# A change to a kernel

A Trainium2 kernel in Tile. Each change is traced through the code before it is run; then its result is given, and at the end why.

## The inputs

From the reference program:

~~~python
D_MODEL = 1024
BATCH = 1
SEQ = 256
DEPTH = 2
N_MIXERS = 2
M_EXPAND = 2
M_D_INNER = M_EXPAND * D_MODEL
M_HEAD_DIM = 64
M_HEADS = M_D_INNER // M_HEAD_DIM
M_GROUPS = 8
M_HPG = M_HEADS // M_GROUPS
M_STATE = 128
M_CONV = 4
M_CHUNK = 128
M_CONV_DIM = M_D_INNER + 2 * M_GROUPS * M_STATE
M_IN_DIM = M_D_INNER + M_CONV_DIM + M_HEADS
M_NORM_GROUP = M_D_INNER // M_GROUPS
A_HEADS = D_MODEL // 128
A_HEAD_DIM = D_MODEL // A_HEADS // 2
A_V_DIM = 2 * A_HEAD_DIM
A_QK_DIM = A_HEADS * 2 * A_HEAD_DIM
A_QBLOCK = 128
FFN_DIM = ((8 * D_MODEL // 3 + 255) // 256) * 256
N_EXPERTS = 8
TOP_K = 2
EXPERT_DIM = 7 * D_MODEL // 2
MOE_BLOCK = 256
EPS = 1e-6
kernel_name = "hybrid_ssd_diffattn_moe_adaln"
~~~

The reference program's inputs, by name, type and shape:

~~~text
x: float32 [1, 256, 1024]
c: float32 [1, 1024]
ada_w0: float32 [1024, 6144]
ada_b0: float32 [6144]
m_w_in: float32 [1024, 6176]
m_conv_w: float32 [4, 4096]
m_conv_b: float32 [4096]
m_dt_bias: float32 [32]
m_a_log: float32 [32]
m_d_skip: float32 [32]
m_norm_g: float32 [2048]
m_w_out: float32 [2048, 1024]
ffn_w_gate: float32 [1024, 2816]
ffn_w_up: float32 [1024, 2816]
ffn_w_down: float32 [2816, 1024]
ada_w1: float32 [1024, 6144]
ada_b1: float32 [6144]
a_w_qkv: float32 [1024, 3072]
a_lam_q1: float32 [64]
a_lam_k1: float32 [64]
a_lam_q2: float32 [64]
a_lam_k2: float32 [64]
a_subln_g: float32 [128]
a_w_o: float32 [1024, 1024]
moe_w_router: float32 [1024, 8]
moe_w_gate: float32 [8, 1024, 3584]
moe_w_up: float32 [8, 1024, 3584]
moe_w_down: float32 [8, 3584, 1024]
final_g: float32 [1024]
~~~

## The kernel

This version passes the check below. Parts that the changes do not touch are left out, as marked.

~~~python
import math
from contextlib import ExitStack
import concourse.bass as bass
import concourse.tile as tile
from concourse import mybir
from concourse._compat import with_exitstack
F32 = mybir.dt.float32
F32R = mybir.dt.float32r
BF = mybir.dt.bfloat16
I32 = mybir.dt.int32
AF = mybir.ActivationFunctionType
OP = mybir.AluOpType
AX = mybir.AxisListType
ET = mybir.EngineType
P = 128
T = 256
D = 1024
KD = D // P
NEG = -1e30
# ... lines 20 to 22 left out
def kernel_body(ctx: ExitStack, tc: tile.TileContext, a, out, stop=None, dbg=None):
    nc = tc.nc
    x_in, c_in = a["x"], a["c"]
    ctx.enter_context(tc.manual_schedule())
# ... lines 27 to 35 stand in the diff
        for s in shape:
            n *= s
        v = t[:, :n]
        if len(shape) == 1:
            return v
        names = "abcd"[:len(shape)]
        pat = "p (" + " ".join(names) + ") -> p " + " ".join(names)
        return v.rearrange(pat, **{names[i]: shape[i] for i in range(len(shape))})
    items = []
    state = {"next": 0, "pop": 0, "turn": 0}
# ... lines 46 to 49 left out
    def gran(u, view):
        items.append(("g", u, view))
    def raw_of(u):
        if u["raw"] is None:
            r = ringp.tile([P, 4096], F32, name="raw", tag="raw", bufs=3)
# ... lines 55 to 58 left out
    def emit_item(i):
        it = items[i]
        if it[0] == "g":
            src = it[2](raw_of(it[1]))
            sh = list(src.shape)
            pool, nb = ringp, 3
            if extra and state["turn"] == 3:
                pool, nb = extra[0], 1
            state["turn"] = (state["turn"] + 1) % 4
            wh = pool.tile([P, 2048], F32R, name="wh", tag="wh", bufs=nb)
            wl = pool.tile([P, 2048], F32R, name="wl", tag="wl", bufs=nb)
            n = sh[1] * sh[2]
            whv = wh[:, :n].rearrange("p (k f) -> p k f", k=sh[1])
            wlv = wl[:, :n].rearrange("p (k f) -> p k f", k=sh[1])
            nc.scalar.activation(whv, src, AF.Copy)
            nc.vector.tensor_sub(wlv, src, whv.bitcast(F32))
# ... lines 75 to 80 stand in the diff
        while state["next"] < len(items) and state["next"] <= i + look:
            n = state["next"]
            if n > i + 1 and items[n][0] == "a" and any(items[m][0] == "a" for m in range(i, n - 1)):
                break
            emit_item(n)
            state["next"] += 1
# ... lines 87 to 89 left out
    def cols_unit(w, c0, n):
        return unit((lambda r: r[:, :KD * n].rearrange("p (k f) -> p k f", k=KD),
                     rows(w, 0, KD)[:, :, c0:c0 + n]))
    def two_cols_unit(w0, c0, w1, c1):
        v0 = lambda r: r[:, :2048].rearrange("p (k f) -> p k f", k=KD)
        v1 = lambda r: r[:, 2048:].rearrange("p (k f) -> p k f", k=KD)
        u = unit((v0, rows(w0, 0, KD)[:, :, c0:c0 + 256]), (v1, rows(w1, 0, KD)[:, :, c1:c1 + 256]))
        gran(u, v0)
        gran(u, v1)
    def colgrans(u):
        for s in range(2):
            gran(u, lambda r, s=s: r.rearrange("p (k f) -> p k f", k=KD)[:, :, s * 256:(s + 1) * 256])
    def kgrans(u):
        for s in range(2):
            gran(u, lambda r, s=s: r.rearrange("p (k f) -> p k f", k=KD)[:, s * 4:s * 4 + 4, :])
    def row_unit(w, r0, n):
        return unit((lambda r: r[:, :n * D].rearrange("p (k f) -> p k f", k=n), rows(w, r0, n)))
# ... lines 107 to 122 stand in the diff
    lamr = const.tile([1, 4, 64], F32, name="lamr")
    for i, n in enumerate(("a_lam_q1", "a_lam_k1", "a_lam_q2", "a_lam_k2")):
        nc.scalar.dma_start(lamr[:, i, :], a[n][None, :])
    ident = const.tile([P, P], F32, name="ident")
    nc.vector.tensor_scalar(ident, jp, 0.0, None, op0=OP.is_equal)
    ones = const.tile([P, P], F32, name="ones")
# ... lines 129 to 145 stand in the diff
        gate[l, 2] = const.tile([P, D], F32, name=f"gate{l}2", tag="gate2")
# ... lines 147 to 176 stand in the diff
    for j in range(4):
        v0 = lambda r: r[:, :2048].rearrange("p (k f) -> p k f", k=KD)
        two_cols_unit(w_in, 4096 + j * 256, w_in, 5120 + j * 256)
        if j:
            items.append(("a", 0, 2 + 2 * j))
        colgrans(cols_unit(w_in, 2048 + j * 512, 512))
        if j:
            items.append(("a", 0, 3 + 2 * j))
# ... lines 185 to 213 left out
    def mm_ws(ps, wh, wl, k, c0, hH, hL, first, last):
        nc.tensor.matmul(ps, wh[:, k, c0:c0 + P], hH, start=first, stop=False)
        nc.tensor.matmul(ps, wh[:, k, c0:c0 + P], hL, start=False, stop=False)
        nc.tensor.matmul(ps, wl[:, k, c0:c0 + P], hH, start=False, stop=last)
    def rms_cols(pool, t, xn):
        st = pool.tile([P, 4], F32, name="st", tag="st", bufs=2)
        nc.scalar.activation(xn, xr[:, t, :], AF.Square, accum_out=st[:, 0:1])
        nc.scalar.preload_act_table_set(LNEXP)
        nc.scalar.activation(st[:, 1:2], st[:, 0:1], AF.Ln, scale=1.0 / D, bias=eps)
        nc.scalar.activation(st[:, 2:3], st[:, 1:2], AF.Exp, scale=-0.5)
        nc.vector.tensor_scalar(st[:, 0:1], st[:, 0:1], 1.0 / D, EPS, op0=OP.mult, op1=OP.add)
        nc.vector.tensor_mul(st[:, 1:2], st[:, 2:3], st[:, 2:3])
        nc.vector.tensor_mul(st[:, 1:2], st[:, 1:2], st[:, 0:1])
        nc.vector.tensor_scalar(st[:, 1:2], st[:, 1:2], -0.5, 1.5, op0=OP.mult, op1=OP.add)
        nc.vector.tensor_mul(st[:, 3:4], st[:, 1:2], st[:, 2:3])
# ... lines 229 to 256 stand in the diff
                s = slice(t * P, (t + 1) * P)
                for half in range(2):
                    nc.tensor.matmul(accs[t][half], yh[:, s], wh[:, i, half * 512:(half + 1) * 512],
                                     start=first and i == 0, stop=False)
                    nc.tensor.matmul(accs[t][half], yh[:, s], wl[:, i, half * 512:(half + 1) * 512],
                                     start=False, stop=False)
                for half in range(2):
                    nc.tensor.matmul(accs[t][half], yl[:, s], wh[:, i, half * 512:(half + 1) * 512],
                                     start=False, stop=last and i == len(ks) - 1)
    def residual(pool, accs, g, t, tag="rtmp", bufs=1):
        for half in range(2):
            s = slice(half * 512, (half + 1) * 512)
            tmp = pool.tile([P, 512], F32, name="rtmp", tag=tag, bufs=bufs)
            nc.vector.tensor_mul(tmp, accs[t][half], g[:, s])
            nc.vector.tensor_add(xr[:, t, s], xr[:, t, s], tmp)
# ... lines 272 to 283 stand in the diff
        nc.vector.tensor_copy(identR, ident[:32, :32])
        cwr = mb.tile([P, P], F32, name="cwr", tag="cb", bufs=2)
        nc.scalar.dma_start(cwr, a["m_conv_w"].rearrange("j (k p) -> (j k) p", p=P))
        taps = mb.tile([P, 4, 32], F32, name="taps")
        ps = bank("T", [4, 32])
        nc.tensor.transpose(ps.rearrange("p j k -> p (j k)"), cwr, ident)
        nc.vector.tensor_copy(taps, ps)
        bc = mb.tile([P, 96], F32, name="bc")
        ps = bank("T")
        nc.tensor.matmul(ps[:, :96], ones[0:1, :], prow, start=True, stop=True)
        nc.vector.tensor_copy(bc, ps[:, :96])
        dcol = mb.tile([P, 16], F32, name="dcol")
        nc.vector.tensor_copy(dcol[0:64, :], bc[0:64, 64:96:2])
        nc.vector.tensor_copy(dcol[64:128, :], bc[64:128, 65:96:2])
        wdt = mb.tile([P, KD, 32], F32, name="wdt", tag="E", bufs=4)
        nc.scalar.dma_start(wdt, rows(w_in, 0, KD)[:, :, 6144:6176])
        wdtH = mb.tile([P, KD, 32], F32R, name="wdtH", tag="E", bufs=4)
# ... lines 301 to 309 stand in the diff
        dec0 = mb.tile([P, 32], F32, name="dec0")
        aH = mb.tile([32, T], F32R, name="aH")
        aL = mb.tile([32, T], F32R, name="aL")
        sm = mb.tile([P, 6, 64], F32, name="sm", tag="xdt", bufs=2)
        dtT = mb.tile([32, T], F32, name="dtT", tag="E", bufs=4)
        def dt_1():
            ps = bank("A")
            for k in range(KD):
                nc.tensor.matmul(ps[:32, :T], wdtH[:, k, :], hH[:, k, :], start=k == 0, stop=False)
                nc.tensor.matmul(ps[:32, :T], wdtH[:, k, :], hL[:, k, :], start=False, stop=False)
                nc.tensor.matmul(ps[:32, :T], wdtL[:, k, :], hH[:, k, :], start=False, stop=k == KD - 1)
            nc.scalar.activation(dtT, ps[:32, :T], AF.Copy)
        def dt_2():
            ps = bank("T", [2, 32])
            for t in range(2):
                nc.tensor.transpose(ps[:, t, :], dtT[:, t * P:(t + 1) * P], ident[:32, :32])
            v, av, e, s, s2, q = (sm[:, i, :] for i in range(6))
            nc.vector.tensor_add(v.rearrange("p (c h) -> p c h", c=2), ps,
                                 bc[:, None, 0:32].to_broadcast([P, 2, 32]))
            nc.vector.scalar_tensor_tensor(av, v, -1.0, v, op0=OP.mult, op1=OP.max)
            nc.scalar.preload_act_table_set(LNEXP)
            nc.scalar.activation(e, av, AF.Exp, scale=-1.0)
            nc.scalar.activation(bc[:, 32:64], bc[:, 32:64], AF.Exp)
            nc.vector.tensor_scalar(s, e, 2.0, None, op0=OP.add)
# ... lines 334 to 343 stand in the diff
            nc.vector.tensor_add(dtf, v, q)
            nc.vector.scalar_tensor_tensor(dta, dt, -1.0, bc[:, None, 32:64].to_broadcast([P, 2, 32]),
                                           op0=OP.mult, op1=OP.mult)
        def dt_3():
# ... lines 348 to 350 left out
            nc.tensor.matmul(ps[:, 2, :], ones, dta[:, 0, :], start=True, stop=True)
            nc.vector.tensor_scalar(nacs, ps[:, 0:2, :], -1.0, None, op0=OP.mult)
            nc.vector.tensor_add(dec0, ps[:, 2, :], nacs[:, 0, :])
            nc.scalar.activation(dec0, dec0, AF.Exp)
# ... lines 355 to 357 left out
            aHv, aLv = (z.rearrange("p (c q) -> p c q", c=2) for z in (aH, aL))
            nc.scalar.activation(aHv, ps[:32], AF.Copy)
# ... lines 360 to 379 left out
        def flush_silu():
# ... lines 381 to 383 left out
        S = {}
        def p1(g, R):
# ... lines 386 to 395 left out
            nc.tensor.transpose(ps[:, :P], BT[g][:, 0:P], ident)
            bt = mb.tile([P, P], F32, name="btok", tag="btok", bufs=2)
            nc.scalar.activation(bt, ps[:, :P], AF.Copy)
            S[g] = dict(xdt=xdt, xdd=xdd, bt=bt, E={}, Cx={})
        def p2(g, R):
            ps = bank("T", [2, P])
            for c in range(2):
                s = slice(c * P, (c + 1) * P)
                nc.tensor.matmul(ps[:, c, :], BT[g][:, s], CT[g][:, s], start=True, stop=True)
            cb = mb.tile([P, 2, P], F32, name="cb", tag="cb", bufs=2)
            nc.scalar.activation(cb, ps, AF.Copy)
            S[g]["cb"] = cb
        def p3(g, R):
            for b in range(2):
                ps = bank(R, [2, 2, P])
                for r in range(2):
# ... lines 412 to 433 stand in the diff
            st = mb.tile([P, T], F32, name="state", tag="state", bufs=1)
            nc.scalar.activation(st, ps, AF.Copy)
# ... lines 436 to 448 stand in the diff
                    for c in range(2):
                        nc.tensor.matmul(o[:, c, :], S[g]["xdt"][:, c, 2 * b + r, :], E[:, r, c], start=True,
                                         stop=c == 0)
                    h = 2 * b + r
                    nc.tensor.matmul(o[:, 1, :], S[g]["st"][:, h * 64:h * 64 + 64], cx[:, r], start=False, stop=True)
                y = y3[:, blk, :]
                nc.vector.scalar_tensor_tensor(y, XS[blk], dcol[:, blk:blk + 1], ps.rearrange("p c q -> p (c q)"),
                                               op0=OP.mult, op1=OP.add)
# ... lines 457 to 459 left out
        def p7(g, R):
            ps = bank("T")[:, :T]
            for b in range(2):
                nc.tensor.matmul(ps, ones, XS[2 * g + b], start=b == 0, stop=b == 1)
            MS[g] = mb.tile([P, T], F32, name="ms", tag="ms", bufs=2)
            nc.scalar.activation(MS[g], ps, AF.Copy)
        def p8(g, R):
            nc.scalar.activation(MS[g], MS[g], AF.Ln, scale=1.0 / 256, bias=eps)
            nc.scalar.activation(MS[g], MS[g], AF.Exp, scale=-0.5)
        def p9(g, R):
            for b in range(2):
                blk = 2 * g + b
                nc.vector.scalar_tensor_tensor(y3[:, blk, :], y3[:, blk, :], pcol[:, 32 + blk:33 + blk], MS[g],
                                               op0=OP.mult, op1=OP.mult)
        def lnexp():
            nc.scalar.preload_act_table_set(LNEXP)
        def run(lst, R):
            for f, *args in lst:
                if args:
                    f(args[0], R)
                else:
                    f()
        for j in range(4):
            g0, g1 = 2 * j - 2, 2 * j - 1
            sched = {}
# ... lines 485 to 495 stand in the diff
            for s, (kind, b) in enumerate(blocks):
                if s % 2 == 0:
                    wh, wl = get()
                in_block(kind, b, wh, wl, (s % 2) * P)
                run(sched.get(s, []), "A")
                if s >= 5 or (j == 0 and s > 3):
# ... lines 502 to 508 stand in the diff
            yl = mb.tile([P, T], F32R, name="yl", tag="yl", bufs=4)
            nc.scalar.activation(yh, y3[:, k, :], AF.Copy)
            nc.vector.tensor_sub(yl, y3[:, k, :], yh.bitcast(F32))
# ... lines 512 to 518 stand in the diff
                5: [(p9, g0), (p9, g1)]}
        split_y(0)
        split_y(1)
        for s in range(8):
            wh, wl = get()
            proj_rows(accs, wh, wl, [Y[2 * s], Y[2 * s + 1]], s == 0, s == 7)
            run(tail.get(s, []), "M")
# ... lines 526 to 528 left out
        for t in range(2):
            residual(mb, accs, gate[0, 2], t, "E", 4)
    if stop == "x0a":
        finish(0)
        return
    lp = ctx.enter_context(tc.tile_pool(name="late", bufs=1))
# ... lines 535 to 542 stand in the diff
                gh, gl = get()
                uh, ul = get()
                for b in range(2):
                    pg, pu = bank("M")[:, :T], bank("T")[:, :T]
                    for ps, wh, wl in ((pg, gh, gl), (pu, uh, ul)):
                        for k in range(KD):
                            mm_ws(ps, wh, wl, k, b * P, hH[:, k, :], hL[:, k, :], k == 0, k == KD - 1)
                    s = fb.tile([P, T], F32, name="s", tag="s", bufs=2)
                    nc.scalar.activation(s, pg, AF.Silu)
                    nc.vector.tensor_mul(s, s, pu)
                    ah = fb.tile([P, T], F32R, name="ah", tag="ah", bufs=6)
                    al = fb.tile([P, T], F32R, name="al", tag="al", bufs=6)
                    nc.scalar.activation(ah, s, AF.Copy)
                    nc.vector.tensor_sub(al, s, ah.bitcast(F32))
                    act[2 * i + b] = (ah, al)
# ... lines 558 to 568 left out
    with tc.tile_pool(name="attn", bufs=1) as ab:
# ... lines 570 to 576 left out
        nc.scalar.activation(l2[:, 0:2], l2[:, 0:2], AF.Exp)
        nc.vector.tensor_sub(l2[:, 2:3], l2[:, 1:2], l2[:, 0:1])
        nc.vector.tensor_scalar(l2[:, 3:4], l2[:, 2:3], -li, None, op0=OP.add)
        ps = bank("T")
        nc.tensor.matmul(ps[:, 0:1], ones[0:1, :], l2[:, 3:4], start=True, stop=True)
        nc.vector.tensor_copy(nlam, ps[:, 0:1])
        nc.vector.tensor_scalar(gsub, pcol[:, 56:57], 1.0 - li, None, op0=OP.mult)
        identb = ab.tile([P, P], BF, name="identb")
        nc.vector.tensor_scalar(identb, jp, 0.0, None, op0=OP.is_equal)
        maskb = ab.tile([P, P], BF, name="maskb")
        nc.vector.tensor_scalar(maskb, jp, 0.0, NEG, op0=OP.is_gt, op1=OP.mult)
        QT = ab.tile([P, 8, T], F32, name="QT")
# ... lines 589 to 595 stand in the diff
            pr = [ab.tile([P, 2, P * (t + 1)], F32, name=f"pr{t}", tag=f"pr{t}", bufs=2) for t in range(2)]
            pss = [bank("A"), bank("A")]
            v = [[pss[j][:, P:3 * P] if t else pss[j][:, :P] for j in range(2)] for t in range(2)]
            for t in (1, 0):
                for j in range(2):
                    s = slice(64 * j, 64 * j + 64)
                    nc.tensor.matmul(v[t][j], QT[s, h, t * P:(t + 1) * P], KT[s, h, :P * (t + 1)],
                                     start=True, stop=False)
                for j in range(2):
                    nc.tensor.matmul(v[t][j][:, t * P:], identb, maskb, start=False, stop=True)
# ... lines 606 to 608 left out
            nc.vector.tensor_scalar(mx[:, 0, :], mx[:, 0, :], -0.125, None, op0=OP.mult)
# ... lines 610 to 654 left out
        sched = {8: [(att_a, 0)], 10: [(att_a, 1)], 11: [(att_b, 0)], 12: [(att_a, 2)], 13: [(att_b, 1)],
# ... lines 656 to 660 left out
        for dst, h0 in ((QT, 0), (KT, 0), (QT, 4), (KT, 4)):
            for q in range(4):
# ... lines 663 to 668 left out
                [f(*z) for f, *z in sched.get(blk, [])]
                blk += 1
            ada_fin(1, 6 + blk // 4 - 1)
        for u in range(2):
            pv = [bank("M"), bank("M")]
            for s in range(2):
                wh, wl = get()
                for t in range(2):
                    for k in range(4):
                        kk = 4 * s + k
                        ts = slice(t * P, (t + 1) * P)
                        nc.tensor.matmul(pv[t], hH[:, kk, ts], wh[:, k, :], start=kk == 0, stop=False)
                        nc.tensor.matmul(pv[t], hH[:, kk, ts], wl[:, k, :], start=False, stop=False)
                        nc.tensor.matmul(pv[t], hL[:, kk, ts], wh[:, k, :], start=False, stop=kk == KD - 1)
                    if s:
                        nc.scalar.activation(V[:, t, u * 512:(u + 1) * 512], pv[t], AF.Copy)
# ... lines 685 to 691 stand in the diff
            proj_rows(accs, wh, wl, [OY[2 * s], OY[2 * s + 1]], s == 0, s == 3)
            [f(*z) for f, *z in tail.get(s, [])]
        for t in range(2):
            residual(ab, accs, gate[1, 2], t)
    if stop == "x1a":
        finish(0)
        return
    NE = 8
# ... lines 700 to 705 stand in the diff
        nc.gpsimd.iota(low, pattern=[[-1, NE], [1, NE]], base=0, channel_multiplier=0,
                       allow_small_or_imprecise_dtypes=True)
        nc.vector.tensor_scalar(low, low, 0.0, None, op0=OP.is_lt)
        strict = eb.tile([P, P], F32, name="strict")
        nc.vector.tensor_scalar(strict, jp, 0.0, None, op0=OP.is_gt)
        wr = eb.tile([P, KD, NE], F32, name="wr")
        nc.scalar.dma_start(wr, rows(a["moe_w_router"], 0, KD))
        xnH = hH.rearrange("p k t -> p (k t)").rearrange("p (t d) -> p t d", t=2)
        xnL = hL.rearrange("p k t -> p (k t)").rearrange("p (t d) -> p t d", t=2)
        hTs = [eb.tile([P, 4, T], F32, name=f"hT{i}", tag=f"y{'hl'[i]}", bufs=1) for i in range(2)]
        for t in range(2):
            xn = eb.tile([P, D], F32, name="xn", tag="xgh", bufs=1)
            rms_cols(const, t, xn)
            for q in range(2):
# ... lines 720 to 722 left out
                for k in range(4):
                    kk = 4 * q + k
# ... lines 725 to 728 left out
                    else:
                        nc.scalar.activation(o, ps[:, k, :], AF.Identity,
                                             scale=mcol[:, 1, 4, kk:kk + 1], bias=mcol[:, 1, 3, kk:kk + 1])
            nc.scalar.activation(xnH[:, t, :], xn, AF.Copy)
            nc.vector.tensor_sub(xnL[:, t, :], xn, xnH[:, t, :].bitcast(F32))
        ps = bank("M")
# ... lines 735 to 738 left out
        ps = bank("T", [2, NE])
# ... lines 740 to 746 left out
        sel = eb.tile([P, 2, NE], F32, name="sel")
# ... lines 748 to 758 left out
        nc.vector.tensor_scalar(sel, rank, 1.5, None, op0=OP.is_lt)
        ps = bank("T", [2, NE])
        nc.tensor.matmul(ps[:, 0, :], strict, sel[:, 0, :], start=True, stop=True)
        nc.tensor.matmul(ps[:, 1, :], ones, sel[:, 0, :], start=True, stop=False)
        nc.tensor.matmul(ps[:, 1, :], strict, sel[:, 1, :], start=False, stop=True)
        nc.vector.scalar_tensor_tensor(pos, ps, 1.0, sel, op0=OP.add, op1=OP.mult)
        nc.vector.tensor_scalar(pos, pos, -1.0, None, op0=OP.add)
        nc.vector.reduce_max(mx, lg, axis=AX.X)
        nc.vector.tensor_sub(gts, lg, mx[:, :, None].to_broadcast([P, 2, NE]))
        nc.scalar.activation(gts, gts, AF.Exp)
        nc.vector.tensor_mul(gts, gts, sel)
        nc.vector.reduce_sum(mx, gts, axis=AX.X)
        nc.vector.reciprocal(mx, mx)
        nc.vector.tensor_mul(gts, gts, mx[:, :, None].to_broadcast([P, 2, NE]))
        cnt = eb.tile([P, NE], F32, name="cnt")
        nc.vector.tensor_add(cnt, sel[:, 0, :], sel[:, 1, :])
        ps = bank("T")
        nc.tensor.matmul(ps[:, :NE], ones, cnt, start=True, stop=True)
        over = eb.tile([P, NE], I32, name="over")
# ... lines 778 to 787 stand in the diff
            for t in range(2):
                nc.vector.tensor_scalar(g[:, t], row, pos[:, t, e:e + 1], None, op0=OP.is_equal)
            xh = eb.tile([P, KD, T], F32R, name="xgh", tag="xgh", bufs=1)
            xl = eb.tile([P, KD, T], F32R, name="xgl", tag="xgl", bufs=1)
            XG[e] = (xh, xl)
            for k in range(KD):
                ps = bank("T")[:, :T]
                n = 0
                for t in range(2):
                    for src in (xnH, xnL):
                        nc.tensor.matmul(ps, src[:, t, k * P:(k + 1) * P], g[:, t], start=n == 0, stop=n == 3)
                        n += 1
                tmp = eb.tile([P, T], F32, name="gtmp", tag="gtmp", bufs=2)
                nc.scalar.activation(tmp, ps, AF.Identity, scale=mcol[:, 1, 4, k:k + 1], bias=mcol[:, 1, 3, k:k + 1])
                nc.vector.tensor_copy(xh[:, k, :], tmp)
                nc.vector.tensor_sub(xl[:, k, :], tmp, xh[:, k, :].bitcast(F32))
            GT[e] = eb.tile([P, 2, 2, P], F32R, name="GT", tag="GT", bufs=2)
            ps = bank("T", [2, 2, P])
            for o in range(2):
                for t in range(2):
                    nc.tensor.transpose(ps[:, o, t, :], g[:, t, o * P:(o + 1) * P].bitcast(F32), ident)
            nc.vector.tensor_copy(GT[e], ps)
        HA, YA = {}, {}
        def up_mm(ps, xg, o, s, wh, wl):
            xh, xl = xg
            sl = slice(o * P, (o + 1) * P)
            for k in range(4):
                kk = 4 * s + k
# ... lines 816 to 855 stand in the diff
                    c = slice(half * 512, (half + 1) * 512)
                    nc.tensor.matmul(y[half], ah[:, kk, :], wh[:, k, c], start=j == 0 and kk == 0, stop=False)
                    nc.tensor.matmul(y[half], ah[:, kk, :], wl[:, k, c], start=False, stop=False)
                for half in range(2):
                    c = slice(half * 512, (half + 1) * 512)
                    nc.tensor.matmul(y[half], al[:, kk, :], wh[:, k, c], start=False,
                                     stop=j == NFC - 1 and kk == 3)
        def down(e, j):
# ... lines 864 to 874 stand in the diff
            for half in range(2):
                nc.scalar.activation(yh[:, half], YA[e][o][half], AF.Copy)
                nc.vector.tensor_sub(yl[:, half], YA[e][o][half], yh[:, half].bitcast(F32))
            for t in range(2):
                for half in range(2):
                    ps = bank("T")
                    nc.tensor.matmul(ps, GT[e][:, o, t, :], yh[:, half], start=True, stop=False)
                    nc.tensor.matmul(ps, GT[e][:, o, t, :], yl[:, half], start=False, stop=True)
                    s = slice(half * 512, (half + 1) * 512)
                    tmp = eb.tile([P, 512], F32, name="ctmp", tag="gtmp", bufs=2)
                    nc.vector.tensor_mul(tmp, ps, gate[1, 5][:, s])
# ... lines 886 to 894 stand in the diff
        load_regs(0)
        gather(0)
        for e in range(NE):
# ... lines 898 to 908 left out
        fg = eb.tile([P, D], F32, name="fg", tag="xgl", bufs=1)
        nc.sync.dma_start(fg, a["final_g"][None, :].to_broadcast([P, D]))
        for t in range(2):
            if stop == "x1b":
                continue
            xn = eb.tile([P, D], F32, name="xn", tag="xgh", bufs=1)
# ... lines 915 to 940 left out
~~~

## The check

Each version is built for the chip and then run in the instruction-level simulator with its race detector on. The run must end, and the outputs must be finite and agree with the reference within bounds. A version can fail by a data race, a semaphore race, a deadlock, NaN or inf, wrong values, a read of memory that it has not written, or a refusal by the build. The simulator fills memory that was never written with NaN and refuses most reads of bytes that still belong to an earlier tile. Tile gives a tile its slot at its first write; tiles of one tag take their slots in the order in which the code first writes them, while other ready work may be reordered; a deadlock over slots is found when the kernel is built. The race detector takes semaphore waits and drains, with what follows from them, as order. Queue order serves between TensorE's matmuls and transposes, except in the row-tile case below; on another engine it does not order a compute instruction's write after an earlier compute instruction's read, whatever the distance. It also counts as data races, when nothing orders them, two engines on one PSUM bank and 32-partition quadrant, reads included; two matmuls from different row tiles of one tiling mode into one bank and quadrant; and two Pool instructions in which different Q7 cores both read or both write the same 16 partitions, the cores being counted from each operand's start partition. A wait on an engine's compute instruction covers its earlier compute instructions. Most reads of SBUF or PSUM bytes last written under another tensor's name are refused, padding included.

## Change 1, to the kernel above

~~~diff
--- before.py
+++ after.py
@@ -27,9 +27,15 @@
     const = ctx.enter_context(tc.tile_pool(name="const", bufs=1))
     psum = ctx.enter_context(tc.tile_pool(name="psum", bufs=1, space=bass.MemoryType.PSUM))
     ringp = ctx.enter_context(tc.tile_pool(name="ring", bufs=1))
-    NB = {"A": 4, "M": 2, "T": 2}
+    groups = {}
+    def banks(**g):
+        groups.clear()
+        groups.update({k: [list(v), 0] for k, v in g.items()})
     def bank(tag, shape=None):
-        t = psum.tile([P, 512], F32, name=f"ps{tag}", tag=f"ps{tag}", bufs=NB[tag])
+        g = groups[tag]
+        n = g[0][g[1] % len(g[0])]
+        g[1] += 1
+        t = psum.tile([P, 512], F32, name=f"ps{tag}", tag=f"bank{n}", bufs=1)
         if shape is None:
             return t
         n = 1
@@ -75,6 +81,10 @@
             ready[i] = (whv, wlv)
         else:
             ready[i] = ada_acc(it[1], it[2])
+    def look_at(n):
+        while state["next"] < n:
+            emit_item(state["next"])
+            state["next"] += 1
     def get(look=2):
         i = state["pop"]
         state["pop"] = i + 1
@@ -107,16 +117,18 @@
     def rowgrans(u, n):
         for s in range(n // 2):
             gran(u, lambda r, s=s: r[:, s * 2048:(s + 1) * 2048].rearrange("p (k f) -> p k f", k=2))
+    banks(M=(0, 1, 2, 3), A=(4, 5), T=(6, 7))
     jp = const.tile([P, P], I32, name="jp")
     nc.gpsimd.iota(jp, pattern=[[1, P]], base=0, channel_multiplier=-1)
     prm = const.tile([57, P], F32, name="prm")
     nc.scalar.dma_start(prm[48:56, :], c_in.rearrange("b (k p) -> (b k) p", p=P))
-    xr = const.tile([P, 2, D], F32, name="xr")
-    for t in range(2):
-        nc.scalar.dma_start(xr[:, t, :], x_in[0, t * P:(t + 1) * P, :])
     nc.scalar.dma_start(prm[0:32, :], a["m_conv_b"].rearrange("(k p) -> k p", p=P))
     nc.scalar.dma_start(prm[32:48, :], a["m_norm_g"].rearrange("(k p) -> k p", p=P))
     nc.scalar.dma_start(prm[56:57, :], a["a_subln_g"][None, :])
+    adab = const.tile([96, P], F32, name="adab")
+    for l in range(2):
+        nc.scalar.dma_start(adab[48 * l:48 * l + 48, :], a[f"ada_b{l}"].rearrange("(k p) -> k p", p=P))
+    xr = const.tile([P, 2, D], F32, name="xr")
     prow = const.tile([1, 96], F32, name="prow")
     for i, n in enumerate(("m_dt_bias", "m_a_log", "m_d_skip")):
         nc.scalar.dma_start(prow[:, i * 32:(i + 1) * 32], a[n][None, :])
@@ -129,17 +141,16 @@
     nc.vector.memset(ones, 1.0)
     eps = const.tile([P, 1], F32, name="eps")
     nc.vector.memset(eps, EPS)
-    biasz = []
-    for i in range(1):
-        b = const.tile([P, 512], F32, name=f"biasz{i}")
-        nc.vector.memset(b, 0.0)
-        biasz.append(b)
     pcol = const.tile([P, 57], F32, name="pcol")
     scol = const.tile([P, KD], F32, name="scol")
     ps = bank("T")
     nc.tensor.transpose(ps[:, :57], prm, ident[:57, :57])
     nc.vector.tensor_copy(pcol, ps[:, :57])
     nc.scalar.activation(scol, ps[:, 48:56], AF.Silu)
+    bcol = const.tile([P, 2, 6, KD], F32, name="bcol")
+    ps = bank("T")
+    nc.tensor.transpose(ps[:, :96], adab, ident[:96, :96])
+    nc.vector.tensor_copy(bcol.rearrange("p l w k -> p (l w k)"), ps[:, :96])
     mcol = const.tile([P, 2, 6, KD], F32, name="mcol")
     gate = {}
     for l in range(2):
@@ -147,30 +158,29 @@
     def ada_acc(l, j):
         r = ringp.tile([P, 4096], F32, name="raw", tag="raw", bufs=3)
         rv = r.rearrange("p (k f) -> p k f", k=KD)
-        bz = biasz[0]
-        nc.sync.dma_start(bz[0:1, :], a[f"ada_b{l}"][None, j * 512:(j + 1) * 512])
         nc.sync.dma_start(rv, rows(a[f"ada_w{l}"], 0, KD)[:, :, j * 512:(j + 1) * 512])
         acc = ringp.tile([P, 512], F32, name="acc", tag="acc", bufs=2)
-        for k in range(KD):
-            nc.vector.scalar_tensor_tensor(acc, rv[:, k, :], scol[:, k:k + 1], acc if k else bz,
-                                           op0=OP.mult, op1=OP.add)
+        nc.vector.tensor_scalar(acc, rv[:, 0, :], scol[:, 0:1], None, op0=OP.mult)
+        for k in range(1, KD):
+            nc.vector.scalar_tensor_tensor(acc, rv[:, k, :], scol[:, k:k + 1], acc, op0=OP.mult, op1=OP.add)
         return acc
     def ada_fin(l, j):
         acc = get()
         w, h = divmod(j, 2)
+        ps = bank("T")
+        for b in range(4):
+            nc.tensor.matmul(ps[:, b:b + 1], acc[:, b * P:(b + 1) * P], ones[:, 0:1], start=True, stop=True)
+        dst = mcol[:, l, w, h * 4:h * 4 + 4]
+        bias = bcol[:, l, w, h * 4:h * 4 + 4]
+        if w in (1, 4):
+            nc.vector.scalar_tensor_tensor(dst, ps[:, 0:4], 1.0, bias, op0=OP.add, op1=OP.add)
+        else:
+            nc.vector.tensor_add(dst, ps[:, 0:4], bias)
         if w in (2, 5):
-            ps = bank("T")
-            nc.tensor.matmul(ps, ones, acc, start=True, stop=True)
-            nc.scalar.activation(gate[l, w][:, h * 512:(h + 1) * 512], ps, AF.Copy)
-        else:
-            ps = bank("T")
+            ps = bank("T", [4, P])
             for b in range(4):
-                nc.tensor.matmul(ps[:, b:b + 1], acc[:, b * P:(b + 1) * P], ones[:, 0:1], start=True, stop=True)
-            dst = mcol[:, l, w, h * 4:h * 4 + 4]
-            if w in (1, 4):
-                nc.vector.tensor_scalar(dst, ps[:, 0:4], 1.0, None, op0=OP.add)
-            else:
-                nc.vector.tensor_copy(dst, ps[:, 0:4])
+                nc.tensor.transpose(ps[:, b, :], dst[:, b:b + 1].to_broadcast([P, P]), ident)
+            nc.scalar.activation(gate[l, w][:, h * 512:(h + 1) * 512], ps.rearrange("p b q -> p (b q)"), AF.Copy)
     for j in range(4):
         items.append(("a", 0, j))
     w_in = a["m_w_in"]
@@ -229,28 +239,34 @@
         nc.vector.tensor_scalar(xn, xr[:, t, :], st[:, 3:4], None, op0=OP.mult)
     hH = const.tile([P, KD, T], F32R, name="hH")
     hL = const.tile([P, KD, T], F32R, name="hL")
-    def norm_h(l, w, scr):
-        if True:
-            for t in range(2):
-                xn = scr[t][:, :D]
-                rms_cols(const, t, xn)
-                h32 = scr[t][:, D:].rearrange("p (k q) -> p k q", k=KD)
-                for q in range(2):
-                    ps = bank("T", [4, P])
-                    for k in range(4):
-                        nc.tensor.transpose(ps[:, k, :], xn[:, (4 * q + k) * P:(4 * q + k + 1) * P], ident)
-                    for k in range(4):
-                        kk = 4 * q + k
-                        if k % 2:
-                            nc.vector.tensor_scalar(h32[:, kk, :], ps[:, k, :], mcol[:, l, w + 1, kk:kk + 1],
-                                                    mcol[:, l, w, kk:kk + 1], op0=OP.mult, op1=OP.add)
-                        else:
-                            nc.scalar.activation(h32[:, kk, :], ps[:, k, :], AF.Identity,
-                                                 scale=mcol[:, l, w + 1, kk:kk + 1], bias=mcol[:, l, w, kk:kk + 1])
-                    s = slice(4 * q, 4 * q + 4)
-                    nc.scalar.activation(hH[:, s, t * P:(t + 1) * P], h32[:, s, :], AF.Copy)
-                    nc.vector.tensor_sub(hL[:, s, t * P:(t + 1) * P], h32[:, s, :],
-                                         hH[:, s, t * P:(t + 1) * P].bitcast(F32))
+    def norm_pre(t, xn, tag):
+        rms_cols(const, t, xn)
+        pt = []
+        for q in range(2):
+            ps = bank(tag, [4, P])
+            for k in range(4):
+                nc.tensor.transpose(ps[:, k, :], xn[:, (4 * q + k) * P:(4 * q + k + 1) * P], ident)
+            pt.append(ps)
+        return pt
+    def affine(o, ps, l, w, kk, eng):
+        if eng:
+            nc.vector.tensor_scalar(o, ps, mcol[:, l, w + 1, kk:kk + 1], mcol[:, l, w, kk:kk + 1],
+                                    op0=OP.mult, op1=OP.add)
+        else:
+            nc.scalar.activation(o, ps, AF.Identity, scale=mcol[:, l, w + 1, kk:kk + 1],
+                                 bias=mcol[:, l, w, kk:kk + 1])
+    def norm_post(l, w, t, pt, h32):
+        for q in range(2):
+            for k in range(4):
+                affine(h32[:, 4 * q + k, :], pt[q][:, k, :], l, w, 4 * q + k, k % 2)
+            s = slice(4 * q, 4 * q + 4)
+            ts = slice(t * P, (t + 1) * P)
+            nc.scalar.activation(hH[:, s, ts], h32[:, s, :], AF.Copy)
+            nc.vector.tensor_sub(hL[:, s, ts], h32[:, s, :], hH[:, s, ts].bitcast(F32))
+    def norm_h(l, w, scr, tag):
+        for t in range(2):
+            pt = norm_pre(t, scr[t][:, :D], tag)
+            norm_post(l, w, t, pt, scr[t][:, D:].rearrange("p (k q) -> p k q", k=KD))
     def proj_rows(accs, wh, wl, ks, first, last, tts=(0, 1)):
         for t in tts:
             for i, (yh, yl) in enumerate(ks):
@@ -272,12 +288,20 @@
     def finish(which):
         for t in range(2):
             nc.sync.dma_start(out[0, t * P:(t + 1) * P, :], xr[:, t, :])
-    for j in range(4):
-        ada_fin(0, j)
     mp = tc.tile_pool(name="mamba", bufs=1)
     with mp as mb:
-        negmask = mb.tile([P, P], F32, name="negmask")
-        nc.vector.tensor_scalar(negmask, jp, 0.0, NEG, op0=OP.is_lt, op1=OP.mult)
+        y3 = mb.tile([P, 16, T], F32, name="y3")
+        y3f = y3.rearrange("p k q -> p (k q)")
+        look_at(2)
+        for t in range(2):
+            nc.sync.dma_start(xr[:, t, :], x_in[0, t * P:(t + 1) * P, :])
+        look_at(3)
+        pts = [norm_pre(t, y3f[:, t * 2 * D:t * 2 * D + D], "M") for t in range(2)]
+        negmask = mb.tile([P, 4, P], BF, name="negmask")
+        for i in range(4):
+            nc.vector.tensor_scalar(negmask[:, i, :], jp, 0.0, NEG, op0=OP.is_lt, op1=OP.mult)
+        identb = mb.tile([P, P], BF, name="identb")
+        nc.vector.tensor_scalar(identb, jp, 0.0, None, op0=OP.is_equal)
         tri = mb.tile([P, P], F32, name="tri")
         nc.vector.tensor_scalar(tri, jp, 0.0, None, op0=OP.is_ge)
         identR = mb.tile([32, 32], F32R, name="identR")
@@ -301,9 +325,10 @@
         wdtL = mb.tile([P, KD, 32], F32R, name="wdtL", tag="E", bufs=4)
         nc.scalar.activation(wdtH, wdt, AF.Copy)
         nc.vector.tensor_sub(wdtL, wdt, wdtH.bitcast(F32))
-        y3 = mb.tile([P, 16, T], F32, name="y3")
-        y3f = y3.rearrange("p k q -> p (k q)")
-        norm_h(0, 0, (y3f[:, :2 * D], y3f[:, 2 * D:]))
+        for j in range(4):
+            ada_fin(0, j)
+        for t in range(2):
+            norm_post(0, 0, t, pts[t], y3f[:, t * 2 * D + D:(t + 1) * 2 * D].rearrange("p (k q) -> p k q", k=KD))
         dt = mb.tile([P, 2, 32], F32, name="dt")
         dta = mb.tile([P, 2, 32], F32, name="dta")
         nacs = mb.tile([P, 2, 32], F32, name="nacs")
@@ -334,10 +359,10 @@
             nc.vector.reciprocal(s, s)
             nc.vector.tensor_mul(s, s, e)
             nc.vector.tensor_mul(s2, s, s)
-            nc.vector.tensor_scalar(q, s2, 2.0 / 19, 2.0 / 17, op0=OP.mult, op1=OP.add)
-            for n in (15, 13, 11, 9, 7, 5, 3, 1):
-                nc.vector.tensor_mul(q, q, s2)
-                nc.vector.tensor_scalar(q, q, 2.0 / n, None, op0=OP.add)
+            nc.vector.tensor_scalar(q, s2, 2.0 / 19, None, op0=OP.mult)
+            for n in (17, 15, 13, 11, 9, 7, 5, 3):
+                nc.vector.scalar_tensor_tensor(q, q, 2.0 / n, s2, op0=OP.add, op1=OP.mult)
+            nc.vector.tensor_scalar(q, q, 2.0, None, op0=OP.add)
             nc.vector.tensor_mul(q, q, s)
             dtf = dt.rearrange("p c h -> p (c h)")
             nc.vector.tensor_scalar(v, v, 0.0, None, op0=OP.max)
@@ -412,22 +437,25 @@
                     h = 4 * g + 2 * b + r
                     sel = identR[:, h:h + 1].to_broadcast([32, P])
                     o = ps[:, r].rearrange("p c q -> p (c q)")
-                    nc.tensor.matmul(o, sel, aH, start=True, stop=False)
-                    nc.tensor.matmul(o, sel, aL, start=False, stop=True)
+                    nc.tensor.matmul(o, sel, aH, start=r == 0, stop=False, skip_group_check=True)
+                    nc.tensor.matmul(o, sel, aL, start=False, stop=r == 1, skip_group_check=True)
+                S[g]["E"][b] = ps
+        def p4(g, R):
+            for b in range(2):
+                ps = S[g]["E"][b]
+                cx = mb.tile([P, 2, P], F32, name="cx", tag="cx", bufs=4)
+                nc.scalar.activation(cx, ps[:, :, 1], AF.Exp)
+                S[g]["Cx"][b] = cx
+            for b in range(2):
+                ps = S[g]["E"][b]
+                nc.tensor.matmul(ps.rearrange("p r c q -> p (r c q)"), identb,
+                                 negmask.rearrange("p i q -> p (i q)"), start=False, stop=True, skip_group_check=True)
                 E = mb.tile([P, 2, 2, P], F32, name="E", tag="E", bufs=4)
                 for r in range(2):
                     h = 4 * g + 2 * b + r
                     for c in range(2):
-                        nc.vector.scalar_tensor_tensor(E[:, r, c], negmask, nacs[:, c, h:h + 1], ps[:, r, c],
-                                                       op0=OP.add, op1=OP.add)
-                cx = mb.tile([P, 2, P], F32, name="cx", tag="cx", bufs=4)
-                S[g]["E"][b], S[g]["Cx"][b] = E, (cx, ps)
-        def p4(g, R):
-            for b in range(2):
-                E = S[g]["E"][b]
-                cx, ps = S[g]["Cx"][b]
-                nc.scalar.activation(cx, ps[:, :, 1], AF.Exp)
-                nc.scalar.activation(E, E, AF.Exp)
+                        nc.scalar.activation(E[:, r, c], ps[:, r, c], AF.Exp, bias=nacs[:, c, h:h + 1])
+                S[g]["E"][b] = E
         def p5(g, R):
             ps = bank("T")[:, :T]
             nc.tensor.matmul(ps, S[g]["bt"], S[g]["xdd"].rearrange("p r d -> p (r d)"), start=True, stop=True)
@@ -436,13 +464,13 @@
             S[g]["st"] = st
             for b in range(2):
                 E = S[g]["E"][b]
-                cx = S[g]["Cx"][b][0]
+                cx = S[g]["Cx"][b]
                 nc.vector.tensor_mul(E, E, S[g]["cb"][:, None].to_broadcast([P, 2, 2, P]))
                 nc.gpsimd.tensor_mul(cx, cx, CT[g][:, None, P:].to_broadcast([P, 2, P]))
         def p6(g, R):
             for b in range(2):
                 blk = 2 * g + b
-                E, cx = S[g]["E"][b], S[g]["Cx"][b][0]
+                E, cx = S[g]["E"][b], S[g]["Cx"][b]
                 ps = bank(R, [2, P])
                 for r in range(2):
                     o = ps[64 * r:64 * r + 64]
@@ -485,11 +513,11 @@
             if j == 0:
                 sched = {0: [(dt_1,)], 1: [(dt_2,)], 3: [(dt_3,), (flush_silu,)]}
             else:
-                e2 = [(lnexp,), (p4, g0), (p4, g1)]
+                e2 = [(lnexp,)]
                 if j > 1:
                     e2 += [(p8, g0 - 2), (p8, g1 - 2)]
-                sched = {0: [(p1, g0)], 1: [(p2, g0), (p3, g0)], 2: [(p1, g1)], 3: [(p2, g1), (p3, g1)],
-                         4: e2 + [(flush_silu,)], 5: [(p5, g0)] + ([(p9, g0 - 2), (p9, g1 - 2)] if j > 1 else []),
+                sched = {0: [(p1, g0), (p3, g0)], 1: [(p2, g0)] + e2 + [(p4, g0)], 2: [(p1, g1), (p3, g1)],
+                         3: [(p2, g1), (p4, g1)], 4: [(flush_silu,)], 5: [(p5, g0)] + ([(p9, g0 - 2), (p9, g1 - 2)] if j > 1 else []),
                          6: [(p6, g0)], 7: [(p5, g1)], 8: [(p6, g1), (p7, g0)], 9: [(p7, g1)]}
             blocks = [("B", 2 * j), ("B", 2 * j + 1), ("C", 2 * j), ("C", 2 * j + 1)]
             blocks += [("x", 4 * j + i) for i in range(4)] + [("z", 4 * j + i) for i in range(4)]
@@ -502,7 +530,8 @@
                     flush_silu()
                 if j and s in (3, 7):
                     ada_fin(0, (2 if s == 3 else 3) + 2 * j)
-        accs = [[bank("A") for _ in range(2)] for _ in range(2)]
+        banks(acc=(4, 5, 0, 1), M=(2, 3), T=(6, 7))
+        accs = [[bank("acc") for _ in range(2)] for _ in range(2)]
         Y = {}
         def split_y(k):
             yh = mb.tile([P, T], F32R, name="yh", tag="yh", bufs=4)
@@ -512,7 +541,7 @@
             Y[k] = (yh, yl)
         g0, g1 = 6, 7
         tail = {0: [(p1, g0), (p2, g0), (p3, g0), (p1, g1)],
-                1: [(lnexp,), (p4, g0), (p2, g1), (p3, g1), (p4, g1), (p8, 4), (p8, 5)],
+                1: [(lnexp,), (p8, 4), (p8, 5), (p4, g0), (p2, g1), (p3, g1), (p4, g1)],
                 2: [(p5, g0), (p9, 4), (p9, 5), (p6, g0)],
                 3: [(p5, g1), (p6, g1), (p7, g0)],
                 4: [(p7, g1), (p8, g0), (p8, g1)],
@@ -535,8 +564,8 @@
     for l in range(2):
         gate[l, 5] = lp.tile([P, D], F32, name=f"gate{l}5", tag="gate5")
     with tc.tile_pool(name="ffn", bufs=1) as fb:
-        norm_h(0, 3, [fb.tile([P, 2 * D], F32, name=f"nscr{i}") for i in range(2)])
-        accs = [[bank("A") for _ in range(2)] for _ in range(2)]
+        norm_h(0, 3, [fb.tile([P, 2 * D], F32, name=f"nscr{i}") for i in range(2)], "T")
+        accs = [[bank("acc") for _ in range(2)] for _ in range(2)]
         act = {}
         for i in range(NF + 1):
             if i < NF:
@@ -589,7 +618,8 @@
         KT = ab.tile([P, 8, T], F32, name="KT")
         V = ab.tile([P, 2, D], F32, name="V")
         oT = ab.tile([P, 8, T], F32, name="oT")
-        norm_h(1, 0, [oT.rearrange("p h t -> p (h t)"), V.rearrange("p t d -> p (t d)")])
+        norm_h(1, 0, [oT.rearrange("p h t -> p (h t)"), V.rearrange("p t d -> p (t d)")], "T")
+        banks(M=(0, 1, 2, 3), A=(4, 5), T=(6, 7))
         AT, OY = {}, {}
         def att_a(h):
             mx = ab.tile([P, 4, 4], F32, name="mx", tag="mx", bufs=2)
@@ -685,7 +715,8 @@
                 [f(*z) for f, *z in sched.get(blk, [])]
                 blk += 1
             ada_fin(1, 10 + u)
-        accs = [[bank("A") for _ in range(2)] for _ in range(2)]
+        banks(acc=(4, 5, 0, 1), M=(2, 3), T=(6, 7))
+        accs = [[bank("acc") for _ in range(2)] for _ in range(2)]
         tail = {0: [(att_c, 4), (att_c, 5), (att_d, 4), (att_d, 5)], 1: [(att_c, 6), (att_c, 7), (att_d, 6), (att_d, 7)]}
         for s in range(4):
             wh, wl = get()
@@ -700,6 +731,7 @@
     state["turn"] = 0
     with tc.tile_pool(name="moe", bufs=1) as eb:
         extra.append(eb)
+        banks(M=(2, 3), A=(4, 5, 0, 1), T=(6, 7))
         row = eb.tile([P, T], F32, name="row")
         nc.gpsimd.iota(row, pattern=[[1, T]], base=0, channel_multiplier=0, allow_small_or_imprecise_dtypes=True)
         low = eb.tile([P, NE, NE], F32, name="low")
@@ -778,10 +810,9 @@
         nc.vector.tensor_scalar(over, ps[:, :NE], 128.5, None, op0=OP.is_gt)
         regs = {}
         ENG = {ET.PE: nc.tensor, ET.Activation: nc.scalar, ET.DVE: nc.vector}
-        def if_over(*engines):
+        def blocks(*engines):
             for arm in tc.Switch({e: regs[e] for e in engines}, 2):
-                if arm == 1:
-                    yield
+                yield range(arm + 1)
         XG, GT = {}, {}
         def gather(e):
             g = eb.tile([P, 2, T], F32R, name="G", tag="G", bufs=1)
@@ -816,40 +847,36 @@
                 nc.tensor.matmul(ps, xh[:, kk, sl], wh[:, k, :], start=kk == 0, stop=False)
                 nc.tensor.matmul(ps, xh[:, kk, sl], wl[:, k, :], start=False, stop=False)
                 nc.tensor.matmul(ps, xl[:, kk, sl], wh[:, k, :], start=False, stop=kk == KD - 1)
-        def glu(key, pg, pu):
-            t = eb.tile([P, 512], F32, name="sil", tag="sil", bufs=2)
+        def glu(t, pg, pu):
             nc.scalar.activation(t, pg, AF.Silu)
             nc.vector.tensor_mul(t, t, pu)
-            HA[key] = t
         def up(e, j):
             pp = [[bank("M"), bank("M")], [bank("T"), bank("T")]]
+            HA[e, j] = [eb.tile([P, 512], F32, name="sil", tag="sil", bufs=2) for _ in range(2)]
             for w in range(2):
                 g = [get(), get()]
-                for s in range(2):
-                    up_mm(pp[0][w], XG[e], 0, s, *g[s])
-                if w == 1:
-                    glu((e, j, 0), *pp[0])
-                for _ in if_over(*((ET.PE,) if w == 0 else (ET.PE, ET.Activation, ET.DVE))):
-                    for s in range(2):
-                        up_mm(pp[1][w], XG[e], 1, s, *g[s])
-                    if w == 1:
-                        glu((e, j, 1), *pp[1])
-        def turn_1(key):
-            ps = bank("T", [4, P])
-            for b in range(4):
-                nc.tensor.transpose(ps[:, b, :], HA[key][:, b * P:(b + 1) * P], ident)
-            ah = eb.tile([P, 4, P], F32R, name="mah", tag="mah", bufs=2)
-            al = eb.tile([P, 4, P], F32R, name="mal", tag="mal", bufs=2)
-            nc.scalar.activation(ah, ps, AF.Copy)
-            nc.vector.tensor_sub(al, ps, ah.bitcast(F32))
-            HA[key] = (ah, al)
+                for bl in blocks(*((ET.PE,) if w == 0 else (ET.PE, ET.Activation, ET.DVE))):
+                    for o in bl:
+                        for s in range(2):
+                            up_mm(pp[o][w], XG[e], o, s, *g[s])
+                        if w == 1:
+                            glu(HA[e, j][o], *pp[o])
         def turn(e, j):
-            turn_1((e, j, 0))
-            for _ in if_over(ET.PE, ET.Activation, ET.DVE):
-                turn_1((e, j, 1))
+            src = HA[e, j]
+            dst = [(eb.tile([P, 4, P], F32R, name="mah", tag="mah", bufs=2),
+                    eb.tile([P, 4, P], F32R, name="mal", tag="mal", bufs=2)) for _ in range(2)]
+            pt = [bank("T", [4, P]) for _ in range(2)]
+            HA[e, j] = dst
+            for bl in blocks(ET.PE, ET.Activation, ET.DVE):
+                for o in bl:
+                    for b in range(4):
+                        nc.tensor.transpose(pt[o][:, b, :], src[o][:, b * P:(b + 1) * P], ident)
+                    ah, al = dst[o]
+                    nc.scalar.activation(ah, pt[o], AF.Copy)
+                    nc.vector.tensor_sub(al, pt[o], ah.bitcast(F32))
         def down_mm(key, y, s, wh, wl):
             e, j, o = key
-            ah, al = HA[key]
+            ah, al = HA[e, j][o]
             for k in range(2):
                 kk = 2 * s + k
                 for half in range(2):
@@ -864,11 +891,10 @@
             if j == 0:
                 YA[e] = [[bank("A"), bank("A")], [bank("A"), bank("A")]]
             g = [get(), get()]
-            for s in range(2):
-                down_mm((e, j, 0), YA[e][0], s, *g[s])
-            for _ in if_over(ET.PE):
-                for s in range(2):
-                    down_mm((e, j, 1), YA[e][1], s, *g[s])
+            for bl in blocks(ET.PE):
+                for o in bl:
+                    for s in range(2):
+                        down_mm((e, j, o), YA[e][o], s, *g[s])
         def combine(e, o):
             yh = eb.tile([P, 2, 512], F32R, name="yh", tag="yh", bufs=1)
             yl = eb.tile([P, 2, 512], F32R, name="yl", tag="yl", bufs=1)
@@ -886,9 +912,9 @@
                     nc.vector.scalar_tensor_tensor(xr[:, t, s], tmp, gts[:, t, e:e + 1], xr[:, t, s],
                                                    op0=OP.mult, op1=OP.add)
         def combines(e):
-            combine(e, 0)
-            for _ in if_over(ET.PE, ET.Activation, ET.DVE):
-                combine(e, 1)
+            for bl in blocks(ET.PE, ET.Activation, ET.DVE):
+                for o in bl:
+                    combine(e, o)
         def load_regs(e):
             for en, eng in ENG.items():
                 regs[en] = eng.value_load(over[0:1, e:e + 1], min_val=0, max_val=1)
~~~

### Trace

1. Diff in order.
 - `bank`: tags `bank{n}`, bufs=1, round robin through `groups`; `banks(...)` regroups.
 - `look_at(n)`: emits items early.
 - `adab`/`bcol` replace `biasz`; `ada_acc` drops the bias; `ada_fin` adds it and builds `gate` by transposes.
 - `norm_h` splits into `norm_pre` and `norm_post`; the first norm's `norm_pre` runs before `ada_fin`.
 - `negmask` becomes BF [P,4,P]; `identb` is new.
 - `dt_2`: polynomial in Horner form.
 - `p3`/`p4`: mask added in PSUM, `E` written by ScalarE; `sched` and `tail` reordered.
 - Regroupings at mamba tail, attention, attention tail, moe.
 - `if_over` becomes `blocks`: both Switch arms hold code.

2. Bias. `adab` row 48l+8w+k takes elements 128(8w+k).. of `ada_b{l}`: 6144 = 48×128, so all 96 rows are written. The transpose gives `ps[:, :96]`, and "p l w k -> p (l w k)" has the same index 48l+8w+k. In `ada_fin`, each matmul gives ps[m,b] = sum over p of acc[p, 128b+m]. Every one has `start=True`, which clears bits only and leaves the data of the other columns, as the Trainium skill's PSUM page states. Then dst = ps + bias, or (ps + 1) + bias for w in (1,4): one PSUM input and one SBUF input, legal on VectorE.

3. Gate. `dst[:, b:b+1].to_broadcast([P, P])` transposed gives ps[m,b,q] = dst[q,b], which is model column 512h+128b+q, the slice that is written. A stride-0 stationary operand also appears in `sel` of `p3`. Values agree. `acc` now starts with `tensor_scalar` on k=0, so it is written before the stt reads it.

4. Early norm. `pts` takes M banks 0,1 for t=0 and 2,3 for t=1. Before `norm_post`, the printed code uses only T (the tap transpose, the `bc` matmul, `ada_fin`). `y3f` parts: t=0 has xn at 0..1023 and h32 at 1024..2047; t=1 starts at 2048 and ends at 4095, inside 16×256 = 4096. `xr` is loaded before `norm_pre`. The four banks stay intact until their reads.

5. `look_at(3)`. Items 0 to 2 are all "a". `raw` has bufs=3, so three loads fit. `acc` has bufs=2: acc0 and acc1 take the slots, and acc2 can be first written only after the matmuls of `ada_fin(0, 0)`, which stand later in the code, behind `norm_pre`. Does this lock? If VectorE kept strict code order, yes: acc2's first `tensor_scalar` stands before the VectorE work of `rms_cols`, whose xn feeds the `norm_pre` transposes, which stand before the `ada_fin` matmuls on TensorE. The break in `get` would have held item 2 back until item 1 is fetched; `look_at` has no such break.

6. Against that, the stated rule orders only first writes of one tag and lets other ready work move. `rms_cols` needs neither acc2 nor its slot, and `ada_fin(0,0)` needs acc0, `bcol`, `ones` and a T bank. So acc2 may wait while these go ahead. The FFN already leans on some such freedom: `gh, gl = get()` then `uh, ul = get()` emit up to item i+3 before item i is used, with `wh` at bufs=3. That case does not show freedom within one engine, however. `tc.manual_schedule()` is entered and its meaning is not printed. This remains a real risk, not a shown failure.

7. `p3`. Each bank holds [2,2,128] = 512 fp32. r=0 `start=True` clears the bank's bits and writes columns 0..255; aL adds. r=1 with start False finds bits clear on 256..511 and overwrites; aL adds. All bits are then set, so `identb` × `negmask` (N=512, one bank) adds everywhere. `cx` reads `ps[:, :, 1]` before that matmul in code, and the tracked dependency keeps it unmasked, as before. The mask is -1e30, finite in bf16; zero products stay 0; exp gives 0. `nacs` enters as a [P,1] bias. The sum equals the earlier three-term one.

8. Banks 4,5 in the loop: p3(g0) at s=0 holds both; p4(g0) at s=1 frees them; p3(g1) at s=2, p4(g1) at s=3; p6 at 6 and 8. Could `p1` of g1 need a bank of R? It stands at s=2 before p3(g1). In the tail, p3(6) holds M 2,3 while p1(7) runs, and the earlier tail had the same hold with M at two slots, so `p1` cannot have taken both through R. Tail step 1 puts p4(6) before p3(7): free. `E` (bufs=4): two tiles at p4(g0), two at p4(g1), read through p6 at 6 and 8, before the next p4.

9. p8 moves from s=4 to s=1: `MS` of g0-2 and g1-2 was written at s=8,9 of the previous j and is read by p9 at s=5. The ln and exp precede it. `flush_silu` stays at 4.

10. Polynomial: (q+2/17)s2 … (q+2/3)s2, then +2, equals the old chain term by term.

11. Regroupings. `acc` (4,5,0,1), M (2,3) and T (6,7) are disjoint. FFN reuses `acc` at count 4, again 4,5,0,1, after the residual. Attention: `pss` takes A 4,5; were they held past `att_a`, att_a(1) at block 10 before att_b(0) at 11 would stick. The lines between are left out. Attention tail: "A" no longer exists, but the old `accs` held all four A slots there, so `att_c` and `att_d` could not have used A.

12. Moe: `pp` takes M 2,3 and T 6,7, freed by the second Switch. `turn` uses T twice, `YA` four A banks. `range(arm + 1)` gives arm 0 o=0 and arm 1 o=0,1; each arm has its own complete up groups, and `down` restarts at j==0 in whichever arm runs. With the flag 0, HA[1], pp[1] and YA[1] are neither written nor read, since each reader is in arm 1 too. `combine` makes its tiles inside the arms; the old arm 1 already did so.

13. Space: `negmask` adds 512 B, `identb` 256, `adab` 512, `bcol` 384; `biasz` gives back 2048. Smaller overall.

14. Weighing. Data, masks, bits and bank lifetimes come out right in the printed lines. The riskiest access is acc2's first write at `look_at(3)` against `acc` bufs=2; the rule that other ready work moves past it closes it, if it applies under manual scheduling. Otherwise a deadlock at build would come first. The forecast is a narrow pass.

Verdict before the run: it passes the check (chance of passing: 57 in 100).

### Result

The version deadlocked.

~~~text
DeadlockException: Deadlock detected!
Tile acc_137 (needed by I-138, InstTensorScalarPtr from kernel.py::163) is waiting for a slot of tag 'acc' (without tag= or offset=, a tile's tag is its name) of pool 'ring' (bufs=2); all of that tag's slots are held by acc_113, acc_124.
Tile raw_296 (needed by I-297, InstDMACopy from kernel.py::62) is waiting for a slot of tag 'raw' (without tag= or offset=, a tile's tag is its name) of pool 'ring' (bufs=3); all of that tag's slots are held by raw_135, raw_230, raw_241.
If the tiles on a line above must be live at the same time, raise bufs= for their tag or give some of them another tag.
  line 963, in kernel: with _tile.TileContext(nc) as tc:
~~~

## Trying a fix

Step 5 found this lock: `acc_137` is item 2's accumulator from `look_at(3)`, `acc_113` and `acc_124` are items 0 and 1; `raw_296` waits behind `raw_135`, item 2's load. Dropping that call lets `get` emit item 2 after `ada_fin(0, 0)`'s matmuls, without a third `acc` slot.

~~~diff
--- before.py
+++ after.py
@@ -296,5 +296,4 @@
         for t in range(2):
             nc.sync.dma_start(xr[:, t, :], x_in[0, t * P:(t + 1) * P, :])
-        look_at(3)
         pts = [norm_pre(t, y3f[:, t * 2 * D:t * 2 * D + D], "M") for t in range(2)]
         negmask = mb.tile([P, 4, P], BF, name="negmask")
~~~

The `get` in `ada_fin(0, 1)` now emits item 2, behind the matmuls that free `acc_113`; items 3, 4 and 5 follow as in the passing kernel. In the printed code, item 2's load keeps its place on the sync queue behind `xr`. No space is added. What remains is a second fault hidden by this one, in the regrouped banks or the two-armed `blocks`; those lifetimes look sound, so a pass is likelier. Chance of passing: 70 in 100.

The patched version passed the check.

The pass confirms that the third early item caused the stop, and no other deadlock shows behind it; the patched version was not run on a chip. The patch cures the fault. It gives up emitting item 2 ahead of the first norm, while the prefetch of items 0 and 1 stays. Raising `bufs` of `acc` to 3 would need 2 KiB more per partition, which the `const`, `ring` and `mamba` pools together do not leave of about 208 KiB; no run tested it.

## Why change 1 failed

The rule is that a tile takes its slot at its first write and waits until a holder is released; the check states the first half, the message shows the second. That VectorE and TensorE keep code order under `tc.manual_schedule()` is inferred; the failure and the pass agree with it. Before the change, all four `ada_fin(0, j)` calls stood ahead of the norm, and the break in `get` kept a third "a" item behind the first one's matmuls.

On a chip. The build stops while the instructions are being ordered, so no program exists and nothing reaches a chip.

The trace in hindsight. Step 6 went wrong. Step 5 had found the cycle and the missing break; step 6 let it go with "So acc2 may wait while these go ahead". That assumed that VectorE work could pass a waiting write, though `tc.manual_schedule()` is printed and the break in `get` holds a third "a" item back. The break pointed the other way, and with the meaning of `tc.manual_schedule()` not printed, that freedom could not be counted on.

The FFN analogy, which step 6 itself half withdrew, shows no such freedom: in the printed lines, the matmuls that release a `wh` slot there need only ScalarE and VectorE work that stands earlier in the code. Step 14 then called the closing rule conditional and still forecast a pass.

To carry over. When a change prefetches more tiles of a tag than `bufs` holds, check that the release of the oldest one needs no work standing behind the blocked first write on its engine. Under `tc.manual_schedule()`, do not count on later work on the same engine passing that write.
